# A change to a kernel

A Trainium2 kernel in raw Bass. Each change is traced through the code before it is run; then its result is given, and at the end why.

## The inputs

From the reference program:

~~~python
D_MODEL = 1024
BATCH = 1
SEQ = 512
DEPTH = 1
HEAD_DIM = 64
RWKV_WIDTH = D_MODEL // 2
RWKV_HEADS = RWKV_WIDTH // HEAD_DIM
ATTN_WIDTH = D_MODEL - RWKV_WIDTH
ATTN_HEADS = ATTN_WIDTH // HEAD_DIM
MIX_WIDTH = RWKV_WIDTH + ATTN_WIDTH
DECAY_RANK = 64
ICLR_RANK = 64
GATE_RANK = 128
RWKV_SPLITS = (RWKV_WIDTH, 2 * RWKV_WIDTH, 3 * RWKV_WIDTH, 3 * RWKV_WIDTH + DECAY_RANK, 3 * RWKV_WIDTH + DECAY_RANK + ICLR_RANK)
RWKV_COLS = 3 * RWKV_WIDTH + DECAY_RANK + ICLR_RANK + GATE_RANK
IN_COLS = RWKV_COLS + 3 * ATTN_WIDTH
DILATED_PATTERNS = ((128, 1), (512, 4), (2048, 16))
ROPE_THETA = 10000.0
PEER_HEADS = 8
PEER_N_KEYS = 128
PEER_N_EXPERTS = PEER_N_KEYS * PEER_N_KEYS
PEER_QUERY_DIM = 256
PEER_SUBKEY_DIM = PEER_QUERY_DIM // 2
PEER_TOPK = 16
PEER_TOKEN_BLOCK = 128
RMS_EPS = 1e-6
GN_EPS = 64e-5
kernel_name = 'hybrid_rwkv7_dilated_attn_peer'
_drawn_inputs = setup_inputs
def setup_inputs(seed: int = 0) -> dict:
    key = jax.random.key(seed)
    ks = jax.random.split(key, 22)
    L, D = DEPTH, D_MODEL
    f32 = jnp.float32
    def nrm(k, shape, scale):
        return jax.random.normal(k, shape, f32) * scale
    return {
        'x': nrm(ks[0], (BATCH, SEQ, D), 1.0),
        'norm_mix': 1.0 + nrm(ks[1], (L, D), 0.02),
        'w_in': nrm(ks[2], (L, D, IN_COLS), D ** -0.5),
        'rwkv_mu': jax.random.uniform(ks[3], (L, RWKV_COLS), f32),
        'rwkv_w0': jax.random.uniform(ks[4], (L, RWKV_WIDTH), f32, -6.0, -1.0),
        'rwkv_w_up': nrm(ks[5], (L, DECAY_RANK, RWKV_WIDTH), 0.1),
        'rwkv_a0': nrm(ks[6], (L, RWKV_WIDTH), 0.1),
        'rwkv_a_up': nrm(ks[7], (L, ICLR_RANK, RWKV_WIDTH), 0.5 * ICLR_RANK ** -0.5),
        'rwkv_g_up': nrm(ks[8], (L, GATE_RANK, RWKV_WIDTH), GATE_RANK ** -0.5),
        'rwkv_k_k': 0.85 + nrm(ks[9], (L, RWKV_WIDTH), 0.02),
        'rwkv_k_a': 1.0 + nrm(ks[10], (L, RWKV_WIDTH), 0.02),
        'rwkv_r_k': nrm(ks[11], (L, RWKV_HEADS, HEAD_DIM), 0.1),
        'rwkv_gn_w': 1.0 + nrm(ks[12], (L, RWKV_WIDTH), 0.02),
        'rwkv_gn_b': nrm(ks[13], (L, RWKV_WIDTH), 0.02),
        'w_out': nrm(ks[14], (L, MIX_WIDTH, D), MIX_WIDTH ** -0.5),
        'norm_ffn': 1.0 + nrm(ks[15], (L, D), 0.02),
        'peer_w_q': nrm(ks[16], (L, D, PEER_HEADS * PEER_QUERY_DIM), D ** -0.5),
        'peer_sub_keys': nrm(ks[17], (L, 2, PEER_N_KEYS, PEER_SUBKEY_DIM), PEER_SUBKEY_DIM ** -0.5),
        'peer_u': nrm(ks[18], (L, PEER_N_EXPERTS, D), D ** -0.5),
        'peer_v': nrm(ks[19], (L, PEER_N_EXPERTS, D), 0.5),
        'norm_final': 1.0 + nrm(ks[20], (D,), 0.02),
    }
def setup_inputs(seed=0):
    import zlib
    import numpy as np
    out = dict(_drawn_inputs(seed))
    spreads = {}
    factors = {}
    for name, (base, spread) in spreads.items():
        noise = np.random.default_rng([zlib.crc32(name.encode()), seed]).standard_normal(out[name].shape)
        drawn = base * np.exp(spread * noise) if base else spread * noise
        out[name] = jnp.asarray(drawn.astype(out[name].dtype))
    for name, factor in factors.items():
        out[name] = (out[name] * factor).astype(out[name].dtype)
    return out
~~~

## The kernel

This version passes the check below. Parts that the changes do not touch are left out, as marked.

~~~python
from contextlib import ExitStack
import concourse.bass as bass
import concourse.mybir as mybir
import numpy as np
F32 = mybir.dt.float32
F32R = mybir.dt.float32r
U32 = mybir.dt.uint32
ALU = mybir.AluOpType
ACT = mybir.ActivationFunctionType
AX = mybir.AxisListType.X
P = 128
D = 1024
T = 512
KT = D // P
TT = T // P
HD = 64
HP = 4
NHD = 2 * HP
C = 64
NCH = T // C
NRW = 14
# ... lines 22 to 31 left out
KAPPA = float(np.exp(-0.5))
# ... lines 33 to 44 left out
def route_tiles():
    tiles = [("h", 0), ("q", 0), ("q", 1)]
    m = 1
    for h in range(1, PH):
        tiles += [("q", 2 * h), ("q", 2 * h + 1)]
        for _ in range((0, 1, 1, 3, 3, 4, 4, 4)[h]):
# ... lines 51 to 58 left out
def build_constants():
    parts = []
    at = 0
    def put(name, a):
        nonlocal at
        a = np.asarray(a, np.float32)
        CONST_COLS[name] = (at, at + a.shape[1])
        at += a.shape[1]
        parts.append(a)
    r = np.arange(P)
    put("ident", np.eye(P))
    put("iota", np.tile(np.arange(P), (P, 1)))
    starts = [0, 16, 24, 32, 40, 44, 48, 52] + list(range(56, 64))
    put("row_starts", np.tile(starts, (P, 1)))
    s, t = r[:, None] % C, np.arange(C)[None, :]
    put("strict", s < t)
    put("inclusive", s <= t)
    for level in range(1, 6):
        m = 1 << level
        put(f"level{level}", (s // (2 * m) == t // (2 * m)) & (s // m % 2 == 0) & (t // m % 2 == 1))
    put("eye", s == t)
    put("level0_t", (s // 2 == t // 2) & (s < t))
    put("block_ones", (r[:, None] // HD == r[None, :] // HD))
    put("ones", np.ones((P, P)))
# ... lines 83 to 89 stand in the diff
    put("sin", np.sin(ang) * np.where(r % HD < HD // 2, -1.0, 1.0)[:, None])
    cols = []
# ... lines 92 to 97 left out
    put("attn_bias", np.concatenate(cols, axis=1))
    put("keep", np.tile((np.arange(T) % C != 0), (P, 1)))
    return np.concatenate(parts, axis=1)
build_constants()
NCONST = max(b for _, b in CONST_COLS.values())
# ... lines 103 to 106 left out
for _name, _n in (("g_mix", KT), ("mu", NRW), ("w0", HP), ("a0", HP), ("k_k", HP), ("k_a", HP), ("r_k", HP),
# ... lines 108 to 111 left out
class Steps:
    def __init__(self, eng, own, counts):
        self.eng, self.own, self.counts, self.last = eng, own, counts, None
    def do(self, ins, signal=None):
        sem = self.own if signal is None else signal
        ins.then_inc(sem, 1)
        self.counts[sem.name] = self.counts.get(sem.name, 0) + 1
        self.last = (sem, self.counts[sem.name])
    def settle(self):
        self.eng.wait_ge(*self.last)
class Shared:
    pass
def next_stage(nc, S):
    for s in S.cleared:
        nc.release_semaphore(s)
    for s in S.stage:
        nc.gpsimd.sem_clear(s)
    S.cleared, S.stage = S.stage, []
def bc(ap, axis, n):
    ap = ap.unsqueeze(axis)
    shape = list(ap.shape)
    shape[axis] = n
# ... lines 134 to 138 left out
def stay_warm(nc, S, bank, n):
    for _ in range(n):
        nc.tensor.matmul(S.ps[:, bank, 0:P], S.const("ident"), S.const("ident"), start=True, stop=True)
def project_and_attend(nc, S, dram):
    sem = S.sem
    with ExitStack() as ctx:
        def sb(name, shape, dt=F32):
            return ctx.enter_context(nc.sbuf_tensor(name, shape, dt))
# ... lines 147 to 163 left out
        bias = over_x[:, R3 * 2 * T:R3 * 2 * T + T]
# ... lines 165 to 172 left out
        K, V, WA = S.zm[:, 4:8, :], S.zm[:, 8:12, :], S.zm[:, 12, :]
# ... lines 174 to 198 left out
        s_sc, s_bias, s_neg, s_exp, s_prob = sem("a_sc"), sem("a_bias"), sem("a_neg"), sem("a_exp"), sem("a_prob")
# ... lines 200 to 206 left out
        block = ctx.enter_context(nc.Block())
# ... lines 208 to 240 left out
        def _(sp):
            def swap(x):
                sp.wait_ge(s_out, taken(NQ0 + x))
                if x >= 2:
                    sp.wait_ge(s_sin, x - 1)
                for to, frm in halves_of_heads():
                    sp.dma_start(rot[to:to + HD // 2, x % 2, :],
                                 S.qk[frm:frm + HD // 2, qk_row(x), :]).then_inc(s_rot[x % 2], 16)
            for n in range(NWIN):
                if n >= RAW:
                    sp.wait_ge(s_lo, n - RAW + 1)
                if n:
                    sp.dma_start(raw[:, n % RAW, :], dram["win_t"][ORDER[n]]).then_inc(s_raw[n % RAW], 16)
                else:
                    for k in range(KT):
                        sp.dma_start(xt[:, k, :], dram["x_t"][k]).then_inc(s_x[k], 16)
                if NQ0 + 4 <= n < NF0 + 4:
                    swap(n - NQ0 - 4)
                if n == 1:
                    sp.dma_start(S.consts_late[:, :], dram["consts"][:, 0:NKEEP]).then_inc(s_const, 16)
                    sp.dma_start(S.consts[:, :], dram["consts"][:, NSCAN:]).then_inc(s_const, 16)
                    sp.dma_start(S.consts_scan[:, :], dram["consts"][:, NKEEP:NSCAN]).then_inc(s_const, 16)
                if n == 3:
                    sp.dma_start(S.up[:, :, :], dram["up"]).then_inc(s_rest, 16)
                    sp.dma_start(S.g_final[:, :], dram["g_final"]).then_inc(s_rest, 16)
        @block.gpsimd
        def _(pool):
            st = Steps(pool, S.own_pool, S.counts)
            st.do(pool.memset(zb[:, :, 0:1], 0.0), s_zero)
            for k in range(1, KT):
                pool.wait_ge(s_sq, k + 1)
                if k > 1:
                    pool.wait_ge(s_sum, k - 1)
                st.do(pool.tensor_tensor(sq[:, 0, :], sq[:, 0, :], sq[:, k, :], ALU.add), s_sum)
            pool.wait_ge(s_const, 48)
            pool.wait_ge(s_xlo, KT)
            for j in range(HP):
                pool.wait_ge(s_z, j + 1)
                st.do(pool.tensor_scalar(to_head[:, j, :], S.const(f"to_head{j}")[:, 0:NHD], S.param("k_k", j),
                                         S.param("k_k", j), ALU.mult, ALU.mult), s_ksq)
                st.do(pool.tensor_tensor(ksq[:, j, :], K[:, j, :], K[:, j, :], ALU.mult), s_ksq)
        @block.scalar
        def _(act):
# ... lines 284 to 298 left out
            def exps(i):
                act.wait_ge(s_neg, i + 1)
                for e in range(2):
                    n = 2 * i + e
                    st.do(act.activation(sm[:, i % R3, e, 0:width(i)], sm[:, i % R3, e, 0:width(i)], ACT.Exp,
                                         bias=nmx[:, n:n + 1], accum_out=den[:, n:n + 1]), s_exp)
# ... lines 305 to 320 left out
            for n in range(1, NF0 + 3):
# ... lines 322 to 331 left out
                if n == NQ0 + 2:
                    act.wait_ge(s_mm, NQ0)
                    act.wait_ge(s_colc, 1)
                    for t in range(TT):
                        st.do(act.activation(S.v_tok[:, t, :], S.ps[:, 4 + t, :], ACT.Copy,
                                             scale=rstd_col[:, t:t + 1]), s_vtok)
# ... lines 338 to 357 left out
        def _(dve):
# ... lines 359 to 435 left out
            for i in range(NS + 1):
# ... lines 437 to 448 left out
                if w >= 0:
                    dve.wait_ge(s_exp, 2 * w + 2)
# ... lines 451 to 469 left out
        def _(pe):
# ... lines 471 to 474 left out
            def square_sum():
                pe.wait_ge(s_const, 48)
                pe.wait_ge(s_sum, KT - 1)
                nc.tensor.matmul(S.ps[:, 3, :], S.const("ones"), sq[:, 0, :], start=True, stop=True).then_inc(s_ms, 1)
# ... lines 479 to 548 left out
            for n in range(NF0):
# ... lines 550 to 558 left out
                if NV0 <= n < NQ0:
                    kk = n - NV0
                    if kk == 0:
                        pe.wait_ge(s_out, AHEAD)
                    for t in range(TT):
                        x = slice(t * P, (t + 1) * P)
                        for j in range(2):
                            k, w = 2 * kk + j, slice(j * T, (j + 1) * T)
# ... lines 567 to 581 left out
            for i in range(NS + 3):
                def fill(count):
                    nonlocal unit
                    for _ in range(count):
# ... lines 586 to 603 left out
                fill(share // 2)
                if i >= 3:
# ... lines 606 to 627 stand in the diff
    elif step == 4:
# ... lines 629 to 719 stand in the diff
    if st.last:
        st.settle()
    if step == 0:
        st.do(v.tensor_reduce(mean, y, AX, ALU.add))
        st.settle()
        st.do(v.tensor_scalar(mean, mean, 1.0 / HD, None, ALU.mult))
    elif step == 1:
        st.do(v.tensor_tensor(y, y, bc(mean, 2, HD), ALU.subtract))
    elif step == 2:
        st.do(v.tensor_tensor(sq, y, y, ALU.mult))
    elif step == 3:
        st.do(v.tensor_reduce(var, sq, AX, ALU.add))
        st.settle()
        st.do(v.tensor_scalar(var, var, 1.0 / HD, GN_EPS, ALU.mult, ALU.add))
        st.settle()
        st.do(v.reciprocal(var, var), S.y_var_ready)
    else:
        dve.wait_ge(S.y_std_ready, half + 1)
        st.do(v.tensor_tensor(y, y, bc(var, 2, HD), ALU.mult), S.y_normed)
def scan(nc, S, dram):
    sem = S.sem
    with ExitStack() as ctx:
        def sb(name, shape, dt=F32):
            return ctx.enter_context(nc.sbuf_tensor(name, shape, dt))
        HC = NCH // 2
        HW = C // 2
        lt = sb("l_t", [P, HC, HP, C])
        rbt = sb("rb_t", [P, NCH, HP, C])
        tt = sb("inverse_t", [P, NCH, HP, C])
        bt = sb("b_t", [P, NCH, HP, C])
# ... lines 750 to 752 left out
        early = sb("v_products", [P, HC, 3, HP, HD])
        late = S.decays[:, :, :, :].rearrange("p w j t -> p (w j t)")[:, 0:HC * 3 * HP * HD].rearrange(
# ... lines 755 to 761 stand in the diff
            return home[:, :, half * HC * C:(half + 1) * HC * C].rearrange("p j (c t) -> p c j t", t=C)
        S.y_sq = S.k_new[:, 0:2, :].rearrange("p a (g i) -> p (a g) i", i=HD)
        st_s = S.zm[:, 13, :].rearrange("p (w j i) -> p w j i", w=2, j=HP)
        o1, us, pre = (S.bs[:, i, 0:HC * C].rearrange("p (j i) -> p j i", j=HP) for i in range(3))
# ... lines 766 to 771 stand in the diff
        s_level, s_turned, s_x, s_xc, s_y, s_yadd = (sem("s_level"), sem("s_turned"), sem("s_x"), sem("s_xc"),
                                                     sem("s_y"), sem("s_yadd"))
# ... lines 774 to 776 left out
        NL = 5
        FULL = HP * C
        par = [slice(0, C), slice(C, P)]
        block = ctx.enter_context(nc.Block())
        yb = S.y_chunk
        row = "p j t -> p (j t)"
        eye = S.const("eye")
# ... lines 784 to 787 left out
        def level_count(half, level, c):
            return half * (HC + NL - 1) + (c + 1 if level == 0 else HC + level)
        def turned_count(half, level, c):
            return (half * NL + level) * (HC // 2) + c // 2 + 1
# ... lines 792 to 794 left out
            return (4, 5, 6, 7) if ch >= HC or ch % 2 == 0 else (0, 1, 2, 3)
        def earlier(ch):
# ... lines 797 to 808 stand in the diff
                    pool.wait_ge(s_tr, HC * (half + 1))
                if level >= LR:
                    pool.wait_ge(s_x, HC * (half * NL + level - LR + 1))
                st.do(pool.tensor_tensor(l_level(half, level)[:, c], lt[:, c],
                                         bc(bc(S.const(f"level{level + 1}"), 1, HP), 1, c.stop - c.start), ALU.mult),
                      s_level)
            def to_chunk_end(ch):
                x = S.bs[:, :, ch * C:(ch + 1) * C]
                pool.wait_ge(s_g1, ch + 1)
                st.do(pool.tensor_tensor(x, x, bc(S.pc[:, :, ch], 2, C), ALU.mult), s_bsp)
# ... lines 819 to 824 stand in the diff
                pool.wait_ge(s_tt0, ch + 1)
                st.do(pool.tensor_tensor(tt[:, ch], tt[:, ch], bc(eye, 1, HP), ALU.add), s_eye)
                pool.wait_ge(s_bev, 2 * ch + 1)
                level_mask(half, 0, slice(c, c + 1))
                if c == HC - 1:
                    for level in range(1, NL):
                        level_mask(half, level, slice(0, HC))
            for j in range(HP):
                pool.wait_ge(s_bonus, j + 1)
                st.do(pool.tensor_tensor(bonus[:, j, :], bonus[:, j, :], S.param("gn_b", j).to_broadcast([P, T]),
                                         ALU.add))
        @block.tensor
        def _(pe):
# ... lines 838 to 875 left out
            def own_product(j, part):
# ... lines 877 to 881 left out
                nc.tensor.matmul(S.ps[:, 6, x], S.rk_ones[:, j, :], bonus[:, j, x], start=True,
                                 stop=True).then_inc(s_rsum, 1)
            def inverses(half):
# ... lines 885 to 889 left out
                for level in range(NL):
                    n = HC * (half * NL + level)
                    m = 2 << level
                    for c in range(HC):
                        if level == 0:
# ... lines 895 to 897 left out
                        pe.wait_ge(s_level, level_count(half, level, c))
                        by_head(cut(level_bank(half, c), 0, C), lambda j, h: l_level(half, level)[h, c, j, :],
                                lambda j, h: halves_apart(tc[h, c, j, :], m)).then_inc(s_x, 1)
                    for c in range(HC):
                        ch = half * HC + c
                        pe.wait_ge(s_xc, n + c + 1)
                        if level:
                            pe.wait_ge(s_turned, turned_count(half, level, c))
                        if level == NL - 1:
# ... lines 907 to 911 left out
            def chain(ch, beside):
# ... lines 913 to 923 left out
                pe.wait_ge(s_uc, ch + 1)
                by_head(cut(0, FULL, C), lambda j, h: bt[h, ch, j, :], lambda j, h: us[h, j, :]).then_inc(s_s, 1)
# ... lines 926 to 933 stand in the diff
                    products(ch - 1)
            products(HC - 1)
            inverses(0)
            pe.wait_ge(s_yadd, HC * NL)
            pe.wait_ge(s_clear, 2)
            pe.wait_ge(s_late, LATE_COUNT)
            for ch in range(HC):
                def beside(place):
# ... lines 942 to 945 left out
                    elif place == 1:
# ... lines 947 to 950 left out
            products(NCH - 1)
            inverses(1)
            pe.wait_ge(s_yadd, 2 * HC * NL)
            for ch in range(HC, NCH):
# ... lines 955 to 958 left out
            stay_warm(nc, S, 4, 5)
        @block.scalar
        def _(act):
            st = Steps(act, S.own_act, S.counts)
            def take_turned(ch):
# ... lines 964 to 966 left out
                for dst, at in ((bt[:, ch], 0), (kt[:, ch % 2], FULL)):
                    st.do(act.activation(dst, cut(banks(ch)[2], at, C), ACT.Copy), s_trev)
            def take_products(ch):
                act.wait_ge(s_pr, ch + 1)
                for o, (bank, at) in enumerate(((3, 0), (3, FULL), (1, 0))):
                    st.do(act.activation(prod(ch, o), cut(banks(ch)[bank], at, C), ACT.Copy), s_prev)
            def inverses(half):
                for level in range(NL):
                    for c in range(HC):
                        act.wait_ge(s_x, HC * (half * NL + level) + c + 1)
                        st.do(act.activation(xz[:, c, :, 0:HW], cut(level_bank(half, c), 0, C)[:, :, 0:HW], ACT.Copy), s_xc)
                    if half and level == NL - 1:
                        act.wait_ge(S.y_var_ready, 1)
                        st.do(act.activation(S.y_var[:, 0, :], S.y_var[:, 0, :], ACT.Sqrt), S.y_std_ready)
# ... lines 981 to 988 stand in the diff
            act.wait_ge(s_clear, 1)
            inverses(0)
# ... lines 991 to 995 left out
            take_products(NCH - 1)
            inverses(1)
            for ch in range(HC, NCH):
                take_u(ch)
        @block.vector
        def _(dve):
            st = Steps(dve, S.own_dve, S.counts)
            v = nc.vector
            def masked(dst, bank, w, mask, signal):
                src = S.ps[:, bank, :].rearrange("p (j w t) -> p j w t", j=HP, w=2)[:, :, w, :]
                st.do(v.tensor_tensor(dst, src, bc(S.const(mask), 1, HP), ALU.mult), signal)
# ... lines 1007 to 1011 left out
            def take_k(ch):
                dve.wait_ge(s_g2, ch + 1)
                if ch >= 2:
                    dve.wait_ge(s_pr, ch - 1)
# ... lines 1016 to 1023 stand in the diff
                for e in range(HC // 2):
                    chs, cs = pair(e)
# ... lines 1026 to 1028 left out
                for level in range(NL):
                    n = HC * (half * NL + level)
                    m = 2 << level
                    for c in range(HC):
                        dve.wait_ge(s_y, n + c + 1)
                        if level == NL - 1:
# ... lines 1035 to 1040 left out
                        if level < NL - 1 and c % 2:
                            chs, cs = pair(c // 2)
                            st.settle()
                            st.do(v.transpose(tt[:, chs].rearrange("p c j t -> p (c j t)"),
# ... lines 1045 to 1052 stand in the diff
                dve.wait_ge(s_yo, ch + 1)
                st.do(v.tensor_tensor(yb[:, ch, :, :], cut(2 + ch % 2, 0, C), prod(ch, 1), ALU.add), s_yc)
            def chain(ch, beside):
# ... lines 1056 to 1062 left out
                st.do(v.tensor_tensor(pre, pre, bc(S.pc[:, :, ch], 2, HD), ALU.mult))
                st.settle()
                beside(0)
                dve.wait_ge(s_s, ch + 1)
# ... lines 1067 to 1076 stand in the diff
            for ch in range(HC):
                def beside(place):
                    (take_b, take_k)[place](HC + ch)
# ... lines 1080 to 1083 left out
            dve.wait_ge(s_prev, 3 * NCH)
            for ch in range(HC, NCH):
# ... lines 1086 to 1090 left out
            take_y(NCH - 1)
def finish(nc, S, dram):
    sem = S.sem
    KA, KB = range(HP, KT), range(HP)
    EARLY = 6
    with ExitStack() as ctx:
        def sb(name, shape, dt=F32):
            return ctx.enter_context(nc.sbuf_tensor(name, shape, dt))
# ... lines 1099 to 1115 left out
        block = ctx.enter_context(nc.Block())
        def turned(q, a, pp, h):
            src = S.ps[:, 6 + a, :].rearrange("p (c h t) -> p c h t", c=4, h=2)
            return (M[h * HD:(h + 1) * HD, 2 * a + pp, q * 256:(q + 1) * 256].rearrange("p (c t) -> p c t", t=C),
                    src[pp * HD:(pp + 1) * HD, :, h, :])
# ... lines 1121 to 1123 left out
        def _(sp):
            sp.dma_start(S.h[:, :, :], dram["x"]).then_inc(s_x, 16)
            for i, k in enumerate(KB):
                sp.wait_ge(s_lo, i + 1)
                sp.dma_start(raw[:, i, :], dram["wout"][k]).then_inc(s_rawb[i], 16)
            sp.dma_start(S.xn_tok[:, :], dram["g_ffn_row"]).then_inc(s_grow, 16)
            sp.wait_ge(s_gated, HP)
            for n in range(RQ):
                sp.dma_start(S.wq_raw[:, n, :], route_source(dram, n)).then_inc(S.wq_in[n], 16)
        @block.scalar
        def _(act):
# ... lines 1135 to 1204 left out
        def _(dve):
# ... lines 1206 to 1216 left out
            def gate(j):
# ... lines 1218 to 1263 left out
            def scale(t):
# ... lines 1265 to 1301 left out
        def _(pe):
# ... lines 1303 to 1373 left out
def route(nc, S, dram):
    sem = S.sem
# ... lines 1376 to 1382 left out
    with ExitStack() as ctx:
        def sb(name, shape, dt=F32):
            return ctx.enter_context(nc.sbuf_tensor(name, shape, dt))
# ... lines 1386 to 1416 left out
        block = ctx.enter_context(nc.Block())
        @block.sync
        def _(sp):
            sp.dma_start(keys[:, :, :], dram["keys_t"]).then_inc(s_k, 16)
            for i in range(RQ, NW + RQ):
                if i - RQ >= SPLIT:
                    sp.wait_ge(s_lo, i - RQ - SPLIT + 1)
                src = route_source(dram, i) if i < NW else dram["u_t"][:, NEARLY + i - NW, :]
                sp.dma_start(raw[:, i % RQ, :], src).then_inc(s_raw[i % RQ], 16)
        @block.gpsimd
        def _(pool):
            st = Steps(pool, S.own_pool, S.counts)
            def weigh(m, w, part):
                pool.wait_ge(s_eq, 2 * m + w + 1)
                rows = slice(part * TH // 4, (part + 1) * TH // 4)
                x = wide[w][:, :, :].rearrange("p (h k) b -> p h k b", k=TOPK)[:, rows]
                st.do(pool.tensor_tensor(x, x, bc((delta[:, rows, :], col_keys[:, rows, :])[w], 2, TOPK), ALU.mult), s_mul)
            for n in range(SPLIT, NW):
                pool.wait_ge(s_hi, n - SPLIT + 1)
                st.do(pool.tensor_tensor(w_lo[:, n % SPL, :], raw[:, n % RQ, :], w_hi[:, n % SPL, :].bitcast(F32),
                                         ALU.subtract), s_lo)
                for m, after in enumerate((12, 23, 34)):
                    if after <= n < after + 4:
                        for part in range(2):
                            weigh(m, (n - after) // 2, 2 * ((n - after) % 2) + part)
            for m in range(2):
                pool.wait_ge(s_hi, NW + m - SPLIT + 1)
                st.do(pool.tensor_tensor(S.u_lo[:, m, :], raw[:, (NW + m) % RQ, :], S.u_hi[:, m, :].bitcast(F32),
                                         ALU.subtract), s_lo)
        @block.scalar
        def _(act):
# ... lines 1448 to 1500 left out
        def _(pe):
# ... lines 1502 to 1541 left out
        def _(dve):
# ... lines 1543 to 1640 left out
def experts(nc, S, dram):
    sem = S.sem
# ... lines 1643 to 1649 left out
    Q = 8
# ... lines 1651 to 1653 left out
    with ExitStack() as ctx:
        def sb(name, shape, dt=F32):
            return ctx.enter_context(nc.sbuf_tensor(name, shape, dt))
# ... lines 1657 to 1663 left out
        with ExitStack() as building:
            def sg(name, shape):
                return building.enter_context(nc.sbuf_tensor(name, shape, F32))
# ... lines 1667 to 1693 left out
        s_dot, s_act, s_mul, s_sum = sem("e_dot"), sem("e_act"), sem("e_mul"), sem("e_sum")
# ... lines 1695 to 1697 left out
        block = ctx.enter_context(nc.Block())
# ... lines 1699 to 1720 left out
        def _(sp):
# ... lines 1722 to 1773 left out
        def _(pool):
            for s in range(NSW):
                pool.wait_ge(s_taken, PER * (s + 1))
                pool.dma_start(dram["gates"][s], stage[s % 2][:, :, :]).then_inc(s_written[s % 2], 16)
            pool.wait_ge(s_used, NSTEP)
            written(pool, 0)
            for i in range(NSEL + LAG):
                if i < NSEL:
                    if i >= GB:
                        pool.wait_ge(s_dot, i - GB + 1)
                    pool.indirect_dma_start(u_sel[:, i % GB, :], None, u_rows,
                                            bass.IndirectOffsetOnAxis(S.expert[:, i:i + 1], 0)).then_inc(
                                                s_usel[i % GB], 16)
                k = i - LAG
                if k == 0:
                    written(pool, 1)
                if k >= 0:
                    if k >= GB:
                        pool.wait_ge(s_sum, k - GB + 1)
                    pool.indirect_dma_start(v_sel[:, k % GB, :], None, v_rows,
                                            bass.IndirectOffsetOnAxis(S.expert[:, k:k + 1], 0)).then_inc(
                                                s_vsel[k % GB], 16)
        @block.scalar
        def _(act):
            def split_u(m):
                if m < NH:
                    act.wait_ge(s_u[(SB + m) % UR], 16 * ((SB + m) // UR + 1))
                    act.wait_ge(s_h, m - 1)
                    act.activation(u_hi[:, m % 2, :], u_raw[:, (SB + m) % UR, :], ACT.Copy).then_inc(s_uhi, 1)
            def mark_rows(r):
                if r >= R:
                    act.wait_ge(s_used, r - R + 1)
                for q in range(Q):
                    act.activation(rows[r % R][:, q, :], S.const("iota"), ACT.Abs,
                                   bias=minus_row[:, r * Q + q:r * Q + q + 1]).then_inc(s_dist, 1)
                act.wait_ge(s_dist, Q * (r // 2 + 1))
                act.activation(rows[r % R][:, :, :], rows[r % R][:, :, :], ACT.Relu, bias=1.0,
                               scale=-1.0).then_inc(s_rows_act, 1)
            def take_gates(r):
# ... lines 1813 to 1819 left out
                act.activation(stage[s % 2][:, :, at:at + Q],
                               S.ps[:, 2 + 2 * (r % R):4 + 2 * (r % R), :].rearrange("p b (t j) -> p j (b t)", j=NKEY),
                               ACT.Copy).then_inc(s_taken, 1)
# ... lines 1823 to 1830 left out
            def selected(b):
                act.wait_ge(s_dot, BATCH * (b + 1))
                x = slice(b * BATCH, (b + 1) * BATCH)
                act.activation(a_sel[:, x], h_sel[:, x], ACT.Gelu).then_inc(s_act, 1)
            def square(t, d):
                act.activation(final_sq[:, d * T:(d + 1) * T], S.h[:, t, d * T:(d + 1) * T], ACT.Square,
                               scale=D ** -0.5, accum_out=ss[:, 2 * t + d:2 * t + d + 1]).then_inc(s_ss, 1)
# ... lines 1838 to 1859 left out
            for n in range(NKEY):
# ... lines 1861 to 1873 left out
                act.activation(v_hi[:, n % 2, :], v_raw[:, n % VR, :], ACT.Copy).then_inc(s_vhi, 1)
                act.wait_ge(s_gated, n + 1)
                act.activation(a_hi[:, n % 2, :], act_g[:, n % 2, :], ACT.Copy).then_inc(s_ahi, 1)
# ... lines 1877 to 1893 left out
        def _(dve):
# ... lines 1895 to 1917 left out
            def combine(k):
                b = k // BATCH
                if k % BATCH == 0:
                    x = slice(b * BATCH, (b + 1) * BATCH)
                    dve.wait_ge(s_act, b + 1)
# ... lines 1923 to 1974 left out
            def scale(i, t):
# ... lines 1976 to 1998 left out
        def _(pe):
# ... lines 2000 to 2054 left out
def build(nc, dram):
    with ExitStack() as ctx:
        def sb(name, shape, dt=F32):
            return ctx.enter_context(nc.sbuf_tensor(name, shape, dt))
        S = Shared()
        S.counts = {}
        S.stage, S.cleared = [], []
# ... lines 2062 to 2064 left out
        S.sem = lambda name: ctx.enter_context(nc.semaphore(name))
        S.wq_in = [S.sem(f"q_raw{i}") for i in range(RQ)]
        S.y_var_ready, S.y_std_ready, S.y_normed, S.y_taken = (S.sem("n_var"), S.sem("n_std"), S.sem("n_y"),
                                                               S.sem("n_taken"))
        S.wout_in = [S.sem(f"m_raw{i}") for i in range(HP)]
        S.route_stored = [S.sem(f"q_ahead{i}") for i in range(3)]
        S.own_dve, S.own_act, S.own_pool = S.sem("own_dve"), S.sem("own_act"), S.sem("own_pool")
        S.sem = stage_sem
        S.ps = ctx.enter_context(nc.psum_tensor("ps", [P, 8, 512], F32))
        S.consts_late = sb("consts_late", [P, NKEEP])
        S.params = sb("params", [P, NPARAM])
        S.g_final = sb("g_final", [P, D])
        def const(name):
            a, b = CONST_COLS[name]
            if b <= NKEEP:
                return S.consts_late[:, a:b]
            return S.consts_scan[:, a - NKEEP:b - NKEEP] if b <= NSCAN else S.consts[:, a - NSCAN:b - NSCAN]
        S.const = const
        S.param = lambda name, j: S.params[:, PARAM_COLS[name][0] + j:PARAM_COLS[name][0] + j + 1]
        S.param_all = lambda name: S.params[:, PARAM_COLS[name][0]:PARAM_COLS[name][1]]
        with ExitStack() as front:
            def sf(name, shape, dt=F32):
                return front.enter_context(nc.sbuf_tensor(name, shape, dt))
            S.mixed = sf("mixed", [P, KT, T])
            S.tab = S.mixed[:, 5:8, :]
            S.y_mean = sf("y_mean", [P, 2, NCH * HP // 2])
            S.y_var = sf("y_var", [P, 2, NCH * HP // 2])
            with ExitStack() as until_finish:
                S.zm = until_finish.enter_context(nc.sbuf_tensor("z_mixed", [P, NRW, T], F32))
                S.gate = until_finish.enter_context(nc.sbuf_tensor("gate", [P, HP, T], F32))
            S.v_chunk = S.mixed[:, 0:HP, :].rearrange("p a t -> p (a t)").rearrange("p (n j i) -> p n j i", n=NCH, j=HP)
            S.kk_inv = S.gate[0:NHD, 0, :]
# ... lines 2097 to 2100 left out
            with ExitStack() as rwkv:
                def sr(name, shape, dt=F32):
                    return rwkv.enter_context(nc.sbuf_tensor(name, shape, dt))
                with ExitStack() as until_scan:
                    S.consts = until_scan.enter_context(nc.sbuf_tensor("consts", [P, NCONST - NSCAN], F32))
                    S.up = until_scan.enter_context(nc.sbuf_tensor("up_weights", [P, 3, T], F32))
# ... lines 2107 to 2109 left out
                with ExitStack() as attn:
                    S.qk = attn.enter_context(nc.sbuf_tensor("qk", [P, NQK, T], F32))
                    S.v_tok = attn.enter_context(nc.sbuf_tensor("v_tok", [P, TT, T], F32))
                    project_and_attend(nc, S, dram)
                    next_stage(nc, S)
                with ExitStack() as chunks:
                    def sc(name, shape, dt=F32):
                        return chunks.enter_context(nc.sbuf_tensor(name, shape, dt))
                    S.bs = sc("b_scaled", [P, HP, T])
                    S.ks = sc("k_scaled", [P, HP, T])
                    S.kk = sc("kk", [P, HP, T])
                    S.pc = sc("chunk_decay", [P, HP, NCH])
                    S.rk_ones = S.zm[:, 12, :].rearrange("p (j c) -> p j c", j=HP)
                    S.ra = sc("r_and_a", [P, HP, NCH, 2, C])
# ... lines 2124 to 2131 stand in the diff
                S.h = sr("h", [P, TT, D])
                with ExitStack() as attention_half:
                    S.wa_hi = attention_half.enter_context(nc.sbuf_tensor("wout_a_hi", [P, HP, D], F32R))
                    S.wa_lo = attention_half.enter_context(nc.sbuf_tensor("wout_a_lo", [P, HP, D], F32R))
# ... lines 2136 to 2142 left out
                next_stage(nc, S)
                route(nc, S, dram)
                next_stage(nc, S)
                experts(nc, S, dram)
def kernel(**inputs):
# ... lines 2148 to 2162 left out
    none = np.zeros((HD, T), np.float32)
    up = np.stack([np.concatenate([a["rwkv_w_up"][0], none], axis=0), np.concatenate([none, a["rwkv_a_up"][0]], axis=0),
                   a["rwkv_g_up"][0]], axis=1)
    arrays = {
# ... lines 2167 to 2171 left out
        "up": f(up),
# ... lines 2173 to 2182 left out
    dram = {k: nc.dram_tensor(f"in_{k}", v.shape, mybir.dt.from_np(v.dtype), kind="ExternalInput").ap()
            for k, v in arrays.items()}
# ... lines 2185 to 2192 left out
~~~

## The check

Each version is built for the chip and then run in the instruction-level simulator with its race detector on. The run must end, and the outputs must be finite and agree with the reference within bounds. A version can fail by a data race, a semaphore race, a deadlock, NaN or inf, wrong values, a read of memory that it has not written, or a refusal by the build. The simulator fills memory that was never written with NaN and refuses most reads of bytes that still belong to an earlier tile.

## Change 1, to the kernel above

~~~diff
--- before.py
+++ after.py
@@ -83,7 +83,7 @@
     for j in range(HP):
         head = 2 * j + r // HD
         put(f"to_head{j}", head[:, None] == r[None, :] % (2 * HP))
-        put(f"from_head{j}", r[:, None] == head[None, :])
+        put(f"minus_from_head{j}", -1.0 * (r[:, None] == head[None, :]))
     inv_freq = np.float32(10000.0) ** (-np.arange(0, HD, 2, dtype=np.float32) / np.float32(HD))
     ang = np.arange(T, dtype=np.float32)[None, :] * inv_freq[r % (HD // 2)][:, None]
     put("cos", np.cos(ang))
@@ -606,22 +606,20 @@
                     values(i - 3)
                 if i == 3:
                     turn_norms()
-def scaled_half(S, dve, v, st, step, half, signal):
-    x = slice(half * T // 2, (half + 1) * T // 2)
-    n = slice(half * NCH // 2, (half + 1) * NCH // 2)
+def scaled_piece(S, v, st, step, chunks, signal):
+    n = slice(*chunks)
+    x = slice(n.start * C, n.stop * C)
     R, K = S.zm[:, 0:4, :], S.zm[:, 4:8, :]
     after = S.after[:, :, x].rearrange("p j (n t) -> p j n t", t=C)
-    k_ = S.kk[:, :, x].rearrange("p j (n t) -> p j n t", t=C)
+    minus_k = S.kk[:, :, x].rearrange("p j (n t) -> p j n t", t=C)
     a_, r_ = S.ra[:, :, n, 0, :], S.ra[:, :, n, 1, :]
     if step == 0:
         st.do(v.tensor_tensor(S.k_new[:, :, x], S.k_new[:, :, x], K[:, :, x], ALU.mult), signal)
     elif step == 1:
-        st.do(v.tensor_tensor(S.b_new[:, :, x], S.b_new[:, :, x], S.kk[:, :, x], ALU.mult), signal)
+        st.do(v.scalar_tensor_tensor(S.b_new[:, :, x], S.b_new[:, :, x], -1.0, S.kk[:, :, x], ALU.mult, ALU.mult), signal)
     elif step == 2:
-        for j in range(HP):
-            st.do(v.scalar_tensor_tensor(a_[:, j, :, 1:C], k_[:, j, :, 1:C], -1.0, after[:, j, :, 0:C - 1], ALU.mult,
-                                         ALU.mult), signal)
-        st.do(v.tensor_scalar(a_[:, :, :, 0], k_[:, :, :, 0], -1.0, None, ALU.mult), signal)
+        st.do(v.tensor_tensor(a_[:, :, :, 1:C], minus_k[:, :, :, 1:C], after[:, :, :, 0:C - 1], ALU.mult), signal)
+        st.do(v.tensor_copy(a_[:, :, :, 0], minus_k[:, :, :, 0]), signal)
     elif step == 3:
         st.do(v.tensor_tensor(r_, R[:, :, x].rearrange("p j (n t) -> p j n t", t=C), after, ALU.mult), signal)
         st.do(v.tensor_copy(S.pc[:, :, n], after[:, :, :, C - 1]), signal)
@@ -629,91 +627,10 @@
         st.do(v.tensor_tensor(S.bs[:, :, x], S.b_new[:, :, x], S.before[:, :, x], ALU.mult), signal)
     else:
         st.do(v.tensor_tensor(S.ks[:, :, x], S.k_new[:, :, x], S.before[:, :, x], ALU.mult), signal)
-LATE_COUNT = 1 + 1 + (HP + 1) + 2 + 1 + 1
-def prepare(nc, S, dram):
-    sem = S.sem
-    with ExitStack() as ctx:
-        def sb(name, shape, dt=F32):
-            return ctx.enter_context(nc.sbuf_tensor(name, shape, dt))
-        sw = sb("decay_rate", [P, HP, T])
-        icl = S.b_new
-        cum = sb("decay_sum", [P, HP, T])
-        omka = sb("one_minus_k_a", [P, HP])
-        K, WA, G = S.zm[:, 4:8, :], S.zm[:, 12, :], S.zm[:, 13, :]
-        s_gsig, s_up, s_act, s_cum, s_exp = sem("r_gsig"), sem("r_up"), sem("r_act"), sem("r_cum"), sem("r_exp")
-        s_pd, s_invb, s_kkd, s_half = sem("r_pd"), sem("r_invb"), sem("r_kkd"), sem("r_half")
-        block = ctx.enter_context(nc.Block())
-        half = slice(0, T // 2), slice(T // 2, T)
-        @block.tensor
-        def _(pe):
-            for j in range(HP):
-                w = slice(j * P, (j + 1) * P)
-                nc.tensor.matmul(S.ps[:, j, :], S.up[0:HD, 0, w], WA[0:HD, :], start=True, stop=True).then_inc(s_up, 1)
-                nc.tensor.matmul(S.ps[:, HP + j, :], S.up[HD:P, 1, w], WA[HD:P, :], start=True,
-                                 stop=True).then_inc(s_up, 1)
-            for j in range(HP):
-                pe.wait_ge(s_act, 2 * j + 1)
-                nc.tensor.matmul(S.ps[:, j, :], S.const(f"from_head{j}")[0:NHD, :], S.kk_inv[:, :], start=True,
-                                 stop=True).then_inc(s_invb, 1)
-            pe.wait_ge(s_gsig, 1)
-            for j in range(HP):
-                nc.tensor.matmul(S.ps[:, HP + j, :], S.up[:, 2, j * P:(j + 1) * P], G, start=True,
-                                 stop=True).then_inc(s_up, 1)
-            pe.wait_ge(s_kkd, 1)
-            stay_warm(nc, S, 0, 26)
-        @block.scalar
-        def _(act):
-            st = Steps(act, S.own_act, S.counts)
-            for j in range(HP):
-                act.wait_ge(s_up, 2 * j + 1)
-                st.do(act.activation(sw[:, j, :], S.ps[:, j, :], ACT.Sigmoid, bias=S.param("w0", j)), s_act)
-                act.wait_ge(s_up, 2 * j + 2)
-                st.do(act.activation(icl[:, j, :], S.ps[:, HP + j, :], ACT.Sigmoid, bias=S.param("a0", j)), s_act)
-            st.do(act.activation(G, G, ACT.Sigmoid), s_gsig)
-            act.wait_ge(s_cum, HP)
-            for x in half:
-                st.do(act.activation(S.after[:, :, x], cum[:, :, x], ACT.Exp, scale=-KAPPA), s_exp)
-                st.do(act.activation(S.before[:, :, x], cum[:, :, x], ACT.Exp, scale=KAPPA), s_exp)
-            for j in range(HP):
-                act.wait_ge(s_up, 2 * HP + j + 1)
-                st.do(act.activation(S.gate[:, j, :], S.ps[:, HP + j, :], ACT.Copy))
-        @block.gpsimd
-        def _(pool):
-            st = Steps(pool, S.own_pool, S.counts)
-            st.do(pool.tensor_scalar(omka[:, :], S.param_all("k_a"), -1.0, 1.0, ALU.mult, ALU.add), s_pd)
-            pool.wait_ge(s_act, 2 * HP)
-            for j in range(HP):
-                st.do(pool.tensor_scalar(S.rk_ones[:, j, :], S.const("block_ones"), S.param("r_k", j), None, ALU.mult))
-        @block.vector
-        def _(dve):
-            st = Steps(dve, S.own_dve, S.counts)
-            v = nc.vector
-            def running_sum(j):
-                dve.wait_ge(s_act, 2 * j + 1)
-                st.do(v.tensor_tensor_scan(cum[:, j, :], S.const("keep"), sw[:, j, :], 0.0, ALU.mult, ALU.add), s_cum)
-            def normed_key(j):
-                dve.wait_ge(s_invb, j + 1)
-                st.do(v.scalar_tensor_tensor(S.kk[:, j, :], K[:, j, :], S.param("k_k", j), S.ps[:, j, :],
-                                             ALU.mult, ALU.mult), s_kkd)
-            for j in range(HP):
-                running_sum(j)
-            dve.wait_ge(s_pd, 1)
-            for j in range(HP):
-                dve.wait_ge(s_act, 2 * j + 2)
-                st.do(v.tensor_scalar(S.k_new[:, j, :], icl[:, j, :], S.param("k_a", j), omka[:, j:j + 1],
-                                      ALU.mult, ALU.add))
-            for j in range(HP):
-                normed_key(j)
-            st.settle()
-            scaled_half(S, dve, v, st, 0, 0, s_half)
-            scaled_half(S, dve, v, st, 1, 0, s_half)
-            dve.wait_ge(s_exp, 1)
-            scaled_half(S, dve, v, st, 3, 0, s_half)
-            scaled_half(S, dve, v, st, 2, 0, s_half)
-            dve.wait_ge(s_exp, 2)
-            st.settle()
-            scaled_half(S, dve, v, st, 4, 0, s_half)
-            scaled_half(S, dve, v, st, 5, 0, s_half)
+LATE_COUNT = 1 + 1 + 2 + 2 + 1 + 1
+PIECE_B, PIECE_K = 6, 7
+PIECES = ((0, NCH // 4), (NCH // 4, NCH // 2))
+LATE = (NCH // 2, NCH)
 def norm_step(S, dve, v, st, step, half):
     y = S.y_chunk[:, half * NCH // 2:(half + 1) * NCH // 2, :, :].rearrange("p c j i -> p (c j) i")
     mean, var, sq = S.y_mean[:, half, :], S.y_var[:, half, :], S.y_sq
@@ -755,7 +672,13 @@
             "p (c o j i) -> p c o j i", c=HC, o=3, j=HP)
         def prod(ch, o):
             return (early if ch < HC else late)[:, ch % HC, o, :, :]
+        with ExitStack() as until_inverse:
+            cum = until_inverse.enter_context(nc.sbuf_tensor("decay_sum", [P, HP, T], F32))
         tc, xz = sb("inverse", [P, HC, HP, C]), sb("level_products", [P, HC, HP, C])
+        omka = sb("one_minus_k_a", [P, HP])
+        sw, icl = S.before, S.b_new
+        K, WA, G = S.zm[:, 4:8, :], S.zm[:, 12, :], S.zm[:, 13, :]
+        first, second = slice(0, T // 2), slice(T // 2, T)
         LR = 3
         def l_level(half, level):
             home = (S.b_new, S.bs, S.ks)[level % LR]
@@ -766,6 +689,11 @@
         bonus, V = S.zm[:, 0:HP, :], S.zm[:, 2 * HP:3 * HP, :]
         s_clear, s_rk, s_rsum, s_bonus = sem("s_clear"), sem("s_rk"), sem("s_rsum"), sem("s_bonus")
         s_late = sem("s_late")
+        s_sw, s_icl, s_gsig, s_up, s_cum, s_exp = (sem("r_sw"), sem("r_icl"), sem("r_gsig"), sem("r_up"), sem("r_cum"),
+                                                   sem("r_exp"))
+        s_pd, s_invb, s_kkd, s_piece, s_gcopy = (sem("r_pd"), sem("r_invb"), sem("r_kkd"), sem("r_piece"),
+                                                 sem("r_gcopy"))
+        s_rate, s_knew, s_rate_late, s_ones = sem("r_rate"), sem("r_knew"), sem("r_rate_late"), sem("r_ones")
         s_g1, s_g2, s_tr, s_pr = sem("s_g1"), sem("s_g2"), sem("s_tr"), sem("s_pr")
         s_bev, s_tt0, s_kev, s_trev, s_prev, s_eye = (sem("s_bev"), sem("s_tt0"), sem("s_kev"), sem("s_trev"),
                                                       sem("s_prev"), sem("s_eye"))
@@ -797,12 +725,26 @@
             return max(ch - 1, 0) if ch <= HC else ch
         @block.sync
         def _(sp):
+            sp.wait_ge(s_up, 3 * HP)
+            sp.wait_ge(s_invb, HP)
+            sp.wait_ge(s_cum, HP)
+            sp.wait_ge(s_ones, HP)
             for i in range(HP):
                 sp.dma_start(S.wout_raw[:, i, :], dram["wout"][HP + i]).then_inc(S.wout_in[i], 16)
         @block.gpsimd
         def _(pool):
             st = Steps(pool, S.own_pool, S.counts)
+            st.do(pool.tensor_scalar(omka[:, :], S.param_all("k_a"), -1.0, 1.0, ALU.mult, ALU.add), s_pd)
+            st.settle()
+            for j in range(HP):
+                pool.wait_ge(s_icl, j + 1)
+                st.do(pool.tensor_scalar(S.k_new[:, j, first], icl[:, j, first], S.param("k_a", j), omka[:, j:j + 1],
+                                         ALU.mult, ALU.add), s_rate)
+            st.settle()
+            st.do(pool.tensor_tensor(S.k_new[:, :, first], S.k_new[:, :, first], K[:, :, first], ALU.mult), s_knew)
+            pool.wait_ge(s_exp, 4)
             st.do(pool.memset(xz[:, :, :, :], 0.0), s_clear)
+            pool.wait_ge(s_up, 3 * HP)
             st.do(pool.memset(st_s[:, 0, :, :], 0.0), s_clear)
             def level_mask(half, level, c):
                 if level == 1:
@@ -819,6 +761,9 @@
             for ch in range(NCH):
                 half, c = divmod(ch, HC)
                 if c == 0 and half:
+                    for j in range(HP):
+                        st.do(pool.tensor_scalar(S.rk_ones[:, j, :], S.const("block_ones"), S.param("r_k", j), None,
+                                                 ALU.mult), s_ones)
                     pool.wait_ge(s_late, LATE_COUNT)
                     st.do(pool.tensor_tensor(bonus, bonus, S.k_new[:, :, :], ALU.mult), s_rk)
                 to_chunk_end(ch)
@@ -926,8 +871,31 @@
                 beside(2)
                 by_head(cut(2 + ch % 2, 0, C), lambda j, h: rbt[h, ch, j, :], lambda j, h: us[h, j, :],
                         start=False).then_inc(s_yo, 1)
+            for j in range(HP):
+                w = slice(j * P, (j + 1) * P)
+                nc.tensor.matmul(S.ps[:, j, :], S.up[0:HD, 0, w], WA[0:HD, :], start=True, stop=True).then_inc(s_up, 1)
+                nc.tensor.matmul(S.ps[:, HP + j, :], S.up[HD:P, 1, w], WA[HD:P, :], start=True,
+                                 stop=True).then_inc(s_up, 1)
+            for j in range(HP):
+                pe.wait_ge(s_sw, j + 1)
+                nc.tensor.matmul(S.ps[:, j, :], S.const(f"minus_from_head{j}")[0:NHD, :], S.kk_inv[:, :], start=True,
+                                 stop=True).then_inc(s_invb, 1)
+            pe.wait_ge(s_gsig, 1)
+            for j in range(HP):
+                pe.wait_ge(s_icl, j + 1)
+                nc.tensor.matmul(S.ps[:, HP + j, :], S.up[:, 2, j * P:(j + 1) * P], G, start=True,
+                                 stop=True).then_inc(s_up, 1)
+            pe.wait_ge(s_kkd, HP)
+            stay_warm(nc, S, 0, 4)
             for ch in range(HC):
+                piece = ch // (HC // 2)
+                pe.wait_ge(s_piece, PIECE_K * piece + PIECE_B)
+                if ch == 1:
+                    pe.wait_ge(s_gcopy, 1)
                 with_b(ch)
+                pe.wait_ge(s_piece, PIECE_K * piece + PIECE_K)
+                if ch == 1:
+                    pe.wait_ge(s_gcopy, HP)
                 with_k(ch)
                 turn_b_and_k(ch)
                 if ch:
@@ -981,8 +949,34 @@
             def take_u(ch):
                 act.wait_ge(s_u, ch + 1)
                 st.do(act.activation(us, cut(1, 0, C), ACT.Copy), s_uc)
+            def sigmoid_rate(j):
+                act.wait_ge(s_up, 2 * j + 1)
+                st.do(act.activation(sw[:, j, :], S.ps[:, j, :], ACT.Sigmoid, bias=S.param("w0", j)), s_sw)
+            def sigmoid_icl(j):
+                act.wait_ge(s_up, 2 * j + 2)
+                st.do(act.activation(icl[:, j, :], S.ps[:, HP + j, :], ACT.Sigmoid, bias=S.param("a0", j)), s_icl)
+            sigmoid_rate(0)
+            for j in range(1, HP):
+                sigmoid_rate(j)
+                sigmoid_icl(j - 1)
+            sigmoid_icl(HP - 1)
+            st.do(act.activation(G, G, ACT.Sigmoid), s_gsig)
+            act.wait_ge(s_cum, HP)
+            for x in (first, second):
+                st.do(act.activation(S.after[:, :, x], cum[:, :, x], ACT.Exp, scale=-KAPPA), s_exp)
+                st.do(act.activation(S.before[:, :, x], cum[:, :, x], ACT.Exp, scale=KAPPA), s_exp)
+            for j in range(HP):
+                act.wait_ge(s_up, 2 * HP + j + 1)
+                if j == 0:
+                    act.wait_ge(s_invb, HP)
+                st.do(act.activation(S.gate[:, j, :], S.ps[:, HP + j, :], ACT.Copy), s_gcopy)
             for ch in range(HC):
                 take_turned(ch)
+                if ch == 0:
+                    act.wait_ge(s_pd, 1)
+                    for j in range(HP):
+                        st.do(act.activation(S.k_new[:, j, second], icl[:, j, second], ACT.Identity,
+                                             scale=S.param("k_a", j), bias=omka[:, j:j + 1]), s_rate_late)
                 if ch:
                     take_products(ch - 1)
             take_products(HC - 1)
@@ -1016,8 +1010,32 @@
                 masked(akt[:, ch % 2], banks(ch)[1], 0, "strict", s_kev)
                 masked(rkt[:, ch % 2], banks(ch)[1], 1, "inclusive", s_kev)
             def other_half(step):
-                st.settle()
-                scaled_half(S, dve, v, st, step, 1, s_late)
+                if step == 0:
+                    dve.wait_ge(s_rate_late, HP)
+                if step == 1:
+                    dve.wait_ge(s_rate_late, HP)
+                if step in (3, 4):
+                    dve.wait_ge(s_exp, step)
+                st.settle()
+                scaled_piece(S, v, st, step, LATE, s_late)
+            def piece(i, steps):
+                for step in steps:
+                    if step == 1:
+                        dve.wait_ge(s_rate, HP)
+                    if step in (3, 4):
+                        dve.wait_ge(s_exp, step - 2)
+                    if step == 5:
+                        dve.wait_ge(s_knew, 1)
+                    if step == 4:
+                        st.settle()
+                    scaled_piece(S, v, st, step, PIECES[i], s_piece)
+            def running_sum(j):
+                dve.wait_ge(s_sw, j + 1)
+                st.do(v.tensor_tensor_scan(cum[:, j, :], S.const("keep"), sw[:, j, :], 0.0, ALU.mult, ALU.add), s_cum)
+            def normed_key(j):
+                dve.wait_ge(s_invb, j + 1)
+                st.do(v.scalar_tensor_tensor(S.kk[:, j, :], K[:, j, :], S.param("k_k", j), S.ps[:, j, :],
+                                             ALU.mult, ALU.mult), s_kkd)
             def inverses(half):
                 def pair(e):
                     return slice(half * HC + 2 * e, half * HC + 2 * e + 2), slice(2 * e, 2 * e + 2)
@@ -1045,8 +1063,8 @@
                                               tc[:, cs].rearrange("p c j t -> p (c j t)")), s_turned)
                     if half and level < NL - 1:
                         norm_step(S, dve, v, st, level, 0)
-                    if not half and level < 2:
-                        other_half((4, 2)[level])
+                    if not half and level < NL - 1:
+                        other_half((4, 2, 0, 5)[level])
                 if half:
                     norm_step(S, dve, v, st, NL - 1, 0)
             def take_y(ch):
@@ -1067,10 +1085,21 @@
                 st.do(v.tensor_tensor(new, pre, cut(0, FULL, C), ALU.add), s_snew)
                 st.settle()
                 beside(1)
+            for j in range(HP):
+                running_sum(j)
+            for j in range(HP):
+                normed_key(j)
+            st.settle()
+            piece(0, (1, 3, 2, 4, 5))
             for ch in range(HC):
                 take_b(ch)
                 take_k(ch)
-                other_half((0, 1, 3, 5)[ch])
+                if ch == 0:
+                    piece(1, (1, 3, 2))
+                elif ch == 1:
+                    piece(1, (4, 5))
+                else:
+                    other_half((1, 3)[ch - 2])
             inverses(0)
             dve.wait_ge(s_clear, 2)
             dve.wait_ge(s_prev, 3 * HC)
@@ -2124,8 +2153,6 @@
                     S.k_new, S.b_new = (sc(name, [P, HP, T]) for name in ("k_new", "b_new"))
                     S.decays = sc("decays", [P, 2, HP, T])
                     S.after, S.before = S.decays[:, 0], S.decays[:, 1]
-                    prepare(nc, S, dram)
-                    next_stage(nc, S)
                     S.y_chunk = S.zm[:, 4:8, :].rearrange("p a (b j i) -> p (a b) j i", b=2, i=HD)
                     scan(nc, S, dram)
                     next_stage(nc, S)
~~~

### Trace

1. The hunks, in order.
- Constants: `from_head{j}` becomes `minus_from_head{j}`, same width, values negated.
- `scaled_half` becomes `scaled_piece` over a chunk range. Steps 1 and 2 move the sign, and `S.kk` now holds minus kk.
- `prepare` is removed. `LATE_COUNT` changes, and `PIECE_B`, `PIECE_K`, `PIECES`, `LATE` are new.
- scan allocations: `cum` in a closed scope before `tc` and `xz`, new `omka`, `sw = S.before`, `icl = S.b_new`.
- New semaphores `s_sw` to `s_ones`.
- sync: four waits before the `wout_raw` DMAs.
- Pool: omka, first-half k_new, the memset waits, and later `rk_ones`.
- PE: rate and icl products, invb, gate products, warm matmuls, waits on `s_piece` and `s_gcopy`.
- ACT: sigmoids, exps, gate copies from banks 4 to 7, late k_new.
- DVE: pieces, scans, normed keys, a new order of late steps.
- build: `prepare` and one `next_stage` go.

2. Sign. PE multiplies `minus_from_head{j}` by `kk_inv`, so `normed_key` gives minus kk. Step 1 computes `b_new * -1.0 * S.kk`, which is b times plus kk. Step 2 computes minus kk times `after`, and a plain copy for the first column. These equal the old values. The old name has no remaining printed user.

3. Counts. Piece 0 runs steps 1, 3, 2, 4, 5 with 1+2+2+1+1 = 7 increments. B operands (b, r, a, bs) are done at 6 and ks at 7, matching `PIECE_B, PIECE_K = 6, 7`. Piece 1 runs (1, 3, 2) after chunk 0 and (4, 5) after chunk 1, reaching 12, 13, 14. PE at ch 2 waits 13 and 14, and DVE issues both before `take_b(2)`, so there is no cycle. The late steps are 1, 3, 4, 2, 0, 5: 1+2+1+2+1+1 = 8, and `LATE_COUNT` is 8. `PIECES` is (0,2),(2,4) and `LATE` is (4,8).

4. icl and k_new. Pool turns icl's first half into k_new and increments `s_rate` to 4. DVE step 1, which overwrites b_new, waits `s_rate, HP`. ACT reads icl's second half and increments `s_rate_late`, and `other_half(1)` waits for 4. `other_half(0)` waits the same. Step 5 of the pieces waits `s_knew, 1`. Pool's whole read of k_new for the bonus waits `s_late`, which DVE reaches after having seen `s_knew`. Closed.

5. Does `sw` in `S.before` get overwritten early? ACT's first exp into `before` follows `act.wait_ge(s_cum, HP)`, after all four scans. Closed. Late products overlay `decays`, but PE waits `s_late, LATE_COUNT` before the chain.

6. `cum` is 4·512·4 = 8192 bytes. `tc` and `xz` are 4·4·64·4 = 4096 bytes each, so they take its bytes. The `xz` memset waits `s_exp, 4`, hence all reads of cum. `tc` is written in `inverses(0)`, and `take_k(2)` before it waits `s_pr, 1`. That product uses what ACT evicts in `take_turned(0)`, which follows the exps. PE's exact wait is left out, yet the operand comes from there. Net growth is `omka`, 16 bytes of data.

7. WA and `rk_ones` share zm row 12. Pool writes `rk_ones` after `pool.wait_ge(s_up, 3 * HP)`. `st_s` shares zm row 13 with G, and its memset follows the same wait. `kk_inv` is `S.gate[0:NHD, 0, :]`, and the first gate copy waits `s_invb, HP`. The sync waits cover readers of `up`, `minus_from_head`, `keep` and `block_ones`. The allocation of `wout_raw` is left out.

8. PSUM in the prologue. Rate products write banks 0..3 and icl products 4..7. invb j reuses bank j after `s_sw, j + 1`. Gate j reuses bank 4+j after `s_icl, j + 1`. `stay_warm(nc, S, 0, 4)` writes bank 0 after `s_kkd, HP`, so after the DVE reads. No overlap up to here.

9. Who empties banks 4..7? ACT does, with `S.gate[:, j, :]` from `S.ps[:, HP + j, :]`, after exps 1 to 4, counted by `s_gcopy`. PE waits on it only under `if ch == 1:`, 1 before `with_b` and HP before `with_k`. Which banks does chunk 0 use? The printed bank function returns `(4, 5, 6, 7) if ch >= HC or ch % 2 == 0 else (0, 1, 2, 3)`. Its def line is left out. It returns a tuple from `ch`, as `banks(ch)[1]` and `banks(ch)[2]` need, while `level_bank(half, c)` is used as one bank. Chunk 0 thus gets 4..7 and chunk 1 gets 0..3. The waits sit at the chunk that does not touch the gate banks.

10. Does another wait order chunk 0 after the gate copies? PE before `with_b(0)` has `s_kkd` 4 and `s_piece` 6. `s_piece` 6 comes from DVE, which has waited `s_rate` 4, `s_exp` 1 and `s_exp` 2. None of these follows a gate copy, since ACT issues exps 3 and 4 and then the copies. `with_k(0)` adds `s_piece` 7, hence `s_knew`, whose Pool chain rests on `s_icl`. That too precedes the copies. Nothing orders the pair.

11. Timing. The Trainium skill gives ScalarE about 0.83 ns per element. Exps 3 and 4 cover 4·256 = 1024 elements each, about 2 µs together before the first gate copy. DVE after exp 2 has one 512-element step 4 left, if step 2 is already done. PE's `with_b(0)` can therefore write bank 4 before gate column 0 has been read, and `with_k(0)` bank 5 likewise. The same skill says that a TensorE write and a ScalarE read of one bank and quadrant collide, and that a semaphore must guard the bank. Even in the other order the two accesses are unordered.

12. Remaining places. Pool's level 0 masks overwrite b_new's first half after `s_bev, 2 * ch + 1`, which follows `s_g1` and so `s_piece` 6 or 13, hence step 4's read. Chunk 1's waits can always be met, because ACT's copies need only `s_up` and `s_invb`. `take_turned(0)` comes after the copies on ACT but cannot hold back `with_b(0)`.

13. Weighing. Counts, signs, aliasing of `cum`, and the b_new and k_new hand-offs close. The fault met first is the unordered TensorE write at chunk 0 into banks 4 to 6 against ACT's gate reads, present on every schedule. The forecast is that the race detector reports a PSUM data race. The doubt is the hidden def line of the bank function.

Verdict before the run: it fails with a data race (chance of passing: 14 in 100).

### Result

The version failed with a data race.

~~~text
PsumBankConflict: PSUM bank conflict (core 0): PE WRITE(ps) and the earlier Activation READ(ps) both use PSUM bank 4, partitions 0-31, and nothing orders them: the earlier instruction is Activation instruction #135 and engine PE is only synchronized with Activation instructions through #132.
Prior Instruction I-3822 : ACT Activation wait:S[r_invb]>=4 out=[dt.float32@gate_set:[[2048, 128], [1, 512]]] in=[dt.float32@ps_set+2048:[[4096, 128], [1, 512]], 0, 1, 0] func=ActivationFunctionType.Copy  update:S[r_gcopy]++1
Current Instruction I-2111 :  PE Matmult wait:S[r_piece]>=6 out=[dt.float32@ps_set+2048:[[4096, 64], [1, 128]]] in=[dt.float32@r_and_a_set:[[4096, 64], [1, 128]], dt.float32@b_scaled_set:[[2048, 64], [1, 64]]] start_tensor_calc=True stop_tensor_calc=True tile_size=(64, 64) tile_position=(0, 0) 
~~~

## Trying a fix

Steps 9 and 10 found this. The `PE WRITE(ps)` on bank 4, waiting `S[r_piece]>=6`, is chunk 0's `with_b`; the Activation READ updating `r_gcopy` is the first gate copy. A repair must move both `s_gcopy` waits from chunk 1 to chunk 0.

~~~diff
--- before.py
+++ after.py
@@ -891,9 +891,9 @@
                 piece = ch // (HC // 2)
                 pe.wait_ge(s_piece, PIECE_K * piece + PIECE_B)
-                if ch == 1:
+                if ch == 0:
                     pe.wait_ge(s_gcopy, 1)
                 with_b(ch)
                 pe.wait_ge(s_piece, PIECE_K * piece + PIECE_K)
-                if ch == 1:
+                if ch == 0:
                     pe.wait_ge(s_gcopy, HP)
                 with_k(ch)
~~~

PE now writes bank 4 only after the first gate copy, and banks 5 to 7 only after all four. The copies wait on `s_cum`, `s_up` and `s_invb`, all fed before this loop, so no cycle arises. Chunk 1 inherits the order. Counts and space stay unchanged. The risk is that `with_b` writes a further bank in left-out lines, or that a hidden second fault appears; both look less likely than a pass. Chance of passing: 85 in 100.

The patched version passed the check.

The pass confirms that both waits at chunk 0 order PE behind the gate copies; neither wait was tested alone, and the patched version was not run on a chip. This cures the fault. It puts `with_b(0)` behind exps three and four and the first gate copy, and `with_k(0)` behind all four copies; `with_b(0)` may still overlap the last three copies, which read banks 5 to 7. "A repair must move both `s_gcopy` waits" is too strict: one `pe.wait_ge(s_gcopy, HP)` before the chunk loop would also order them.

## Why change 1 failed

The rule that decides the case is that two engines on one PSUM bank and quadrant must be ordered by a semaphore. It comes from the check's message and from the Trainium skill's PSUM page. By that page an overlap on a chip raises `PSUM_COLLISION` and mostly gives the reader wrong data, so the fault can spoil the result on a chip too (not run). Before the change these copies stood in `prepare`'s own block, apart from scan's matmuls.

The trace in hindsight. The forecast was right, and steps 9 and 10 decided it. Step 12 is false where it says "ACT's copies need only `s_up` and `s_invb`". They also stand behind `act.wait_ge(s_cum, HP)` on the same queue; that wait can still be met, and the patched version ran to its end. Step 9 rested on the hidden def line of the bank function, and the message's bank 4 for that matmul bears its reading out. Step 6 left PE's wait for `s_pr` open, and its placement of `tc` and `xz` over `cum` was assumed; the patched version's pass shows no fault there. The other counts, 7, 14 and 8, recount correctly.

To carry over. When a stage is merged into the next one's block, list for each PSUM bank the last access by one engine and the first new access by another, and check that the guarding wait stands before the iteration that really uses that bank, not its alternate.
